# A change to a kernel

A Trainium2 kernel in raw Bass. Each change is traced through the code before it is run; then its result is given, and at the end why.

## The inputs

From the reference program:

~~~python
D_MODEL = 1024
BATCH = 1
SEQ = 512
DEPTH = 1
GRID_W = 64
CTX_LEN = 256
EPS = 1e-6
N_MOD = 6
SSD_EXPAND = 2
D_SSD = SSD_EXPAND * D_MODEL
SSD_HEADDIM = 64
SSD_HEADS = D_SSD // SSD_HEADDIM
SSD_GROUPS = 4
SSD_HPG = SSD_HEADS // SSD_GROUPS
SSD_STATE = 128
SSD_CONV = 3
SSD_CHUNK = 128
D_BC = SSD_GROUPS * SSD_STATE
D_XBC = D_SSD + 2 * D_BC
DT_MIN = 1e-3
DT_MAX = 1e-1
ATT_HEADS = 16
ATT_KV_HEADS = 4
ATT_GROUP = ATT_HEADS // ATT_KV_HEADS
ATT_HEADDIM = 64
WINDOW = 128
ATT_BLOCK = 128
D_Q = ATT_HEADS * ATT_HEADDIM
D_KV = ATT_KV_HEADS * ATT_HEADDIM
ROPE_BASE = 10000.0
D_FF = 2816
FFN_CONV = 3
N_BRANCH = 2
Z0 = 0
XBC0 = Z0 + D_SSD
DT0 = XBC0 + D_XBC
Q0 = DT0 + 2 * SSD_HEADS
K0 = Q0 + D_Q
V0 = K0 + D_KV
G0 = V0 + D_KV
D_IN = G0 + N_BRANCH * D_MODEL
CHUNK = 64
MEM_LEN = 256
NEG = -1e30
FOX_HEAD_DIM = 64
D_FOX = 3 * D_MODEL // 4
FOX_HEADS = D_FOX // FOX_HEAD_DIM
Q_BLOCK = 128
D_S5 = 3 * D_MODEL // 4
S5_GROUP = 16
S5_GROUPS = D_S5 // S5_GROUP
def setup_inputs(seed=0):
    out = dict(first_inputs(seed))
    for name, value in second_inputs(seed + 1).items():
        if name != "x":
            out[name + "_2"] = value
    return out
def setup_inputs(seed=0):
    import zlib
    import numpy as np
    out = dict(_drawn_inputs(seed))
    spreads = {}
    factors = {'ctx': 3.76,
     'b_mod': 5.101,
     'norm1_g': 4.253,
     'norm2_g': 3.496,
     'ssd_conv_b': 8.0,
     'ssd_d': 51.156,
     'ssd_norm_g': 6.457,
     'att_sink': 8.0,
     'ffn_conv_b': 8.0,
     'g_norm_2': 8.0,
     'g_mem_norm_2': 8.0,
     'g_final_2': 8.349,
     'b_merge_2': 41.701,
     'lam_re_2': 64.0,
     'lam_im_2': 64.0,
     'log_step_2': 62.712,
     's5_b_re_2': 64.0,
     's5_b_im_2': 64.0,
     's5_c_re_2': 64.0,
     's5_c_im_2': 64.0,
     'b_glu_2': 64.0}
    for name, (base, spread) in spreads.items():
        noise = np.random.default_rng([zlib.crc32(name.encode()), seed]).standard_normal(out[name].shape)
        drawn = base * np.exp(spread * noise) if base else spread * noise
        out[name] = __import__('jax').numpy.asarray(drawn.astype(out[name].dtype))
    for name, factor in factors.items():
        out[name] = (out[name] * factor).astype(out[name].dtype)
    return out
~~~

## The kernel

This version passes the check below. Parts that the changes do not touch are left out, as marked.

~~~python
from contextlib import ExitStack
import numpy as np
import concourse.bass as bass
from concourse import mybir
ALU = mybir.AluOpType
ACT = mybir.ActivationFunctionType
F32 = mybir.dt.float32
F32R = mybir.dt.float32r
BF16 = mybir.dt.bfloat16
AXX = mybir.AxisListType.X
P = 128
EPS = 1e-6
# ... lines 13 to 16 left out
RAWS = 4
# ... lines 18 to 36 left out
    def wait_ge(self, points):
        for name, v in points:
            if self.seen.get(name, 0) < v:
                self.seen[name] = v
                self.e.wait_ge(self.sems[name], v)
    def here(self):
        return [self.recent]
class Signal:
    def __init__(self, table, sems, sem, name, engine=None, by=1):
        sems[name] = sem
        self.table, self.sem, self.name, self.engine, self.by, self.n = table, sem, name, engine, by, 0
    def mark(self, *events):
        self.n += self.by
        if self.engine is not None:
            self.engine.recent = (self.name, self.n)
        for k in events:
            self.table.points.setdefault(k, []).append((self.name, self.n))
        return self.sem, self.by
# ... lines 55 to 63 left out
        before, self.users[k] = self.users[k], use
# ... lines 65 to 77 left out
    at, done, out = [0] * len(tasks), [0.0] * len(tasks), []
# ... lines 79 to 139 left out
def weighted_mods():
    out, late = [], []
    for j in range(4, 12):
        for n in range(4):
            out.append([("mod", j, n)] + (late.pop(0) if late else []))
# ... lines 145 to 163 left out
def beside_window():
# ... lines 165 to 169 left out
    out.insert(2, (0.0, [("root", "y")]))
# ... lines 171 to 174 left out
def fox_steps():
# ... lines 176 to 190 left out
    for h in range(12):
        t = apply(h)
        out += fill[h] + lag(scores(h + 1) if h < 11 else [], t[:4], 0) + late.get(h, []) + t[4:]
# ... lines 194 to 224 left out
def powers_ops():
    ops = [("a", "first", 0)] + [("a", x, k) for k in (1, 2, 4) for x in ("re", "im")] + [("a", "turn", 0)]
    ops += [("z8", "phase", i) for i in range(3)]
    for tab in ("z8", "q8"):
        ops.append((tab, "first", 0))
# ... lines 230 to 233 left out
def order():
    mod = lambda j: [[("mod", j, n)] for n in range(4)]
    a, b, c, d = mod(2), mod(0), mod(3), mod(1)
    o = [("init",), ("norm1",), ("bring",)] + a[0] + a[1] + [("total", "in"), ("root", "in")] + a[2] + a[3] + [("modt", 2)]
# ... lines 238 to 251 left out
    o += [("qout", 1), ("gate", 0), ("gateout", 0), ("qrot", 0), ("gate", 1), ("gateout", 1), ("qrot", 1), ("gate", 2), ("gateout", 2)]
    first, rest = window_steps()
    o += [s for _, t in first for s in t] + [("gate", 3), ("gateout", 3)] + merge(rest, beside_window())
# ... lines 255 to 265 stand in the diff
    o += sum(([("h2", k)] * (k > 1) + [("duo", ("up", 0), ("up", 22), k)] for k in range(8)), []) + [("mkout", m) for m in range(4)]
    for m in range(22):
        o += [("up", m), ("up", 22 + m), ("act", m)]
    o += sum(([("sums", "x2", m - 1)] * (m > 0) + [("down", m)] + [("memin",)] * (m == 1) for m in range(8)), [])
    o += [("root", "x2"), ("mv", 0, 0), ("total", "x2"), ("mv", 0, 1), ("memback",), ("tmout", "w_mv", 0, 0), ("tmout", "w_mv", 0, 1), ("rms", "x2")]
# ... lines 271 to 296 left out
def gemm_of(s):
# ... lines 298 to 312 left out
    one = {"z": ("w_z", 8, "hT"), "gate": ("w_g", 8, "hT"), "oa": ("w_oa", 8, "qp"), "os": ("w_os", 16, "yp"),
           "wout": ("w_out", 8, "mp"), "up": ("w_up", 8, "h2"), "down": ("w_down", 22, "pr"), "u": ("w_u", 8, "H"),
           "fq": ("w_fqk", 8, "H"), "gf": ("w_gf", 8, "H"), "qm": ("w_qm", 8, "H"), "gm": ("w_gm", 8, "H"),
           "gs": ("w_gs", 8, "H"), "glu": ("w_glu", 6, "yg5"), "out2": ("w_out2", 8, "mp2")}.get(k)
# ... lines 317 to 323 stand in the diff
        return [((gemm_of(x)[0], x[1], 0, 1024), 1024, True) for x in s[1:3]] if s[3] == 0 else []
    if s == ("bring",):
        return [(("w_dt", 0, 0, 512), 512, True), (("w_xbc", 0, 0, 1024), 1024, True)]
# ... lines 327 to 335 left out
class Plan:
    def __init__(self):
        self.order = order()
        self.blocks, self.first, self.upto, self.pair, self.loads = [], {}, [], [], []
        i = 0
        for s in self.order:
            mine = blocks_of(s)
            if mine:
                self.first[s] = len(self.blocks)
                if s[0] == "bring":
                    self.first["dt", 0], self.first["xbc", 0, 0] = len(self.blocks), len(self.blocks) + 1
                if s[0] == "duo":
                    self.first[s[1]], self.first[s[2]] = len(self.blocks), len(self.blocks) + 1
                self.blocks += mine
        for _, _, split in self.blocks:
            self.pair.append(i if split else None)
# ... lines 352 to 355 left out
        for t, s in enumerate(self.order):
            mine = blocks_of(s)
            if mine:
# ... lines 359 to 363 left out
                else:
                    n = max(n, min(self.split_at[more - 1] + 1 if more <= len(self.split_at) else len(self.blocks), base + RAWS - 1))
                load = max(load, n + RAWS, base + RAWS) if t >= start else base
            elif s[0] == "duo" and s[3] == 7:
                n = max(n, min(self.split_at[done + AHEAD - 1] + 1, base + RAWS - 1))
                load = max(load, n + RAWS)
            elif s == ("dtx", 0):
                load = max(load, RAWS)
            elif s == ("dtx", 2):
                n = self.split_at[done + AHEAD - 2] + 1
                load = n + RAWS
# ... lines 375 to 378 left out
        first = [self.first[s] for s in self.order[a:b] if s in self.first]
        lo, hi = min(first) + AHEAD + 1, max(first) + AHEAD + 1
        own = {self.first[s] for s in (("mk", 2), ("mk", 3), ("mv", 1, 0), ("mv", 1, 1)) if s in self.first}
        self.low = ["dve" if lo <= p < hi or p in own else "pool" for p in range(len(self.blocks))]
def program(nc, A, out, plan, before):
    ctx = ExitStack()
    with ctx:
        table, sems = Table(), {}
        def signal(name, engine=None, by=1):
            return Signal(table, sems, ctx.enter_context(nc.semaphore(name)), name, engine, by)
        def at(*event):
            return before.points[event] if before else []
        def slot(ring, use):
            return before.slots[ring, use] if before else 0
        def take(engine, ring, use):
            k, user = ring.take(use)
            if user is not None:
                engine.wait_ge(at("free", ring.name, user))
            return k
        PE, ACTE, DVE, POOL, SP = (Engine(e, sems, n) for e, n in (
            (nc.tensor, "PE"), (nc.scalar, "ACT"), (nc.vector, "DVE"), (nc.gpsimd, "POOL"), (nc.sync, "SP")))
        FOUR = (PE, ACTE, DVE, POOL)
        gemm_done, mod_done, sums_done, turned = (signal(n, PE) for n in ("gemm_done", "mod_done", "sums_done", "turned"))
        ssd_done, scores_done, mixed, s5_done = (signal(n, PE) for n in ("ssd_done", "scores_done", "mixed", "s5_done"))
        w_high, x_high, a_moved, a_func, a_step = (signal(n, ACTE) for n in ("w_high", "x_high", "a_moved", "a_func", "a_step"))
        v_wlow, v_xlow, v_moved, v_made, v_step = (signal(n, DVE) for n in ("v_wlow", "v_xlow", "v_moved", "v_made", "v_step"))
# ... lines 405 to 410 stand in the diff
        vec_in, const_in, row_in, cs_out, y_out, rope_in, x_again, mem_in, spill_out, s5_in, x_back, o_out, k_out, k_in, y5_in, kv_back, hm_out, hm_in = (
            signal(n, by=16) for n in ("vec_in", "const_in", "row_in", "cs_out", "y_out", "rope_in", "x_again", "mem_in",
                                       "spill_out", "s5_in", "x_back", "o_out", "k_out", "k_in", "y5_in", "kv_back", "hm_out", "hm_in"))
        u_out = [signal(f"u_out{i}", by=16) for i in range(2)]
        y5_out = [signal(f"y5_out{i}", by=16) for i in range(2)]
        f_row = [signal(f"f_row{i}", by=16) for i in range(4)]
        swap_in = [signal(f"swap_in{i}", by=16) for i in range(2)]
        u_in = [signal(f"u_in{i}", by=16) for i in range(3)]
        def sbuf(name, shape, kb, dt=F32):
            return nc.alloc_sbuf_tensor_at(name, shape, dt, offset=384 + int(kb * 1024))
# ... lines 421 to 428 left out
        raww = sbuf("raww", [P, RAWS, 1024], 0)
# ... lines 430 to 435 left out
        cs_ = small("cs_", [P, 48])
# ... lines 437 to 467 left out
        st = sbuf("st", [P, 2, 4, 512], 151)
        st0 = [sbuf(f"st0{d}", [P, 512], kb) for d, kb in ((0, 167), (1, 52))]
        csT, ecsT = sbuf("csT", [64, L], 167), sbuf("ecsT", [64, L], 169)
# ... lines 471 to 477 stand in the diff
        csm, wdec, etot = sbuf("csm", [P, 6, 64], 219), sbuf("wdec", [P, 6, 64], 220.5), sbuf("etot", [P, 6, 64], 222)
        lndt = sbuf("lndt", [P, 4, 64], 208)
        csd = A["csd"]
# ... lines 481 to 487 left out
        raw = sbuf("raw", [P, 2, L], 176)
# ... lines 489 to 554 left out
        PAIR = {
            "hT": (lambda k: hT_h[:, k, :], lambda k: hT_l[:, k, :]),
            "qp": (lambda k: qp_h[:, k, :], lambda k: qp_l[:, k, :]),
# ... lines 558 to 573 left out
        def bank(use, ring, wide=1):
            if ring == OLDEST:
                b = min((0, 1, 3, 4, 5, 6, 7), key=lambda j: given[j])
            else:
                i = turn.get(ring, 0)
# ... lines 579 to 621 left out
        NORM = {"in": (sq1, LT, 8, sq1_ring), "mem": (sqm, LC, 8, sqm_ring)}
        for n in ("x1", "x2", "x2f", "x4"):
            NORM[n] = (sq4, L, 8, sq4_ring)
        TOTAL = {"x1": ([accn[:, 0, :]], 4), "x2": ([accn[:, 0, :], accn[:, 1, :]], 4), "x4": ([accn[:, 0, :]], 4), "mem": ([sqm[:, 0, :]], 2)}
# ... lines 626 to 632 left out
        def tensor_program():
# ... lines 634 to 637 left out
            def gemm(s):
# ... lines 639 to 641 left out
                for n, k0 in enumerate(range(0, kt, 8)):
                    p = plan.first[s] + n
                    i = plan.pair[p] % PAIRS
                    kk = min(8, kt - k0)
                    PE.wait_ge(at("split", p))
                    for (t0, t1), b in zip(cols, banks):
                        o = ps[:, b, 0:t1 - t0]
                        for k in range(k0, k0 + kk):
                            c = slice((k - k0) * 128, (k - k0 + 1) * 128)
                            PE.wait_ge(at("pair", x, k))
# ... lines 652 to 656 left out
            def narrow(s, M, x, cols):
# ... lines 658 to 661 left out
                for t0, t1 in cols:
                    o = ps[0:M, bank((s, t0), ring_of_gemms[0]), 0:t1 - t0]
                    for k in range(8):
                        c = slice(k * M, (k + 1) * M)
                        PE.wait_ge(at("pair", x, k))
# ... lines 667 to 670 left out
            def add_up(n, j, names):
                b = bank(("stat", n), {"in": (5,), "mem": ring_of_gemms[0]}.get(n, (7,))) if j == 0 else bank_of(("stat", n))
                for i, name in enumerate(names):
# ... lines 674 to 679 left out
                    last.then_inc(*sums_done.mark(("free", ring.name, (name, j)), *[("sum", n)] * (j == KT - 1 and i == len(names) - 1)))
# ... lines 681 to 687 left out
            def token_major(s):
# ... lines 689 to 697 left out
                for k in range(8):
# ... lines 699 to 701 left out
                    PE.wait_ge(at("pair", x, k))
# ... lines 703 to 706 left out
            for s in plan.order:
# ... lines 708 to 716 left out
                elif k == "total":
# ... lines 718 to 737 left out
                    last.then_inc(*sums_done.mark(("sum", n), *[("free", "sq4", (name, 7)) for name in parts_of(n) if n != "mem"]))
                elif k == "duo":
# ... lines 740 to 746 left out
                    PE.wait_ge(at("pair", gemm_of(two[0])[3], q))
# ... lines 748 to 778 left out
                elif k == "modsum":
                    j = s[1]
                    b = bank(("mod", j), ring_of_gemms[0])
                    PE.wait_ge(at("weighed", j))
# ... lines 783 to 786 left out
                elif k == "mod":
# ... lines 788 to 791 left out
                    PE.wait_ge(at("modulation landed", j, n))
# ... lines 793 to 805 left out
                elif k == "dtx":
# ... lines 807 to 818 left out
                    for q in two:
                        PE.wait_ge(at("pair", "hT", q))
# ... lines 821 to 990 left out
                elif k == "s5k":
                    m = s[1]
                    b = bank(s, OLDEST)
                    PE.wait_ge(at("B by pairs", m))
# ... lines 995 to 1088 left out
        def scalar_program():
            e = ACTE.e
            def split_high(upto):
                while high[0] < len(plan.split_at) and plan.split_at[high[0]] < upto:
                    p = plan.split_at[high[0]]
                    n, i = plan.blocks[p][1], high[0] % PAIRS
                    ACTE.wait_ge(at("landed", p))
                    if high[0] >= PAIRS:
                        ACTE.wait_ge(at("used", plan.split_at[high[0] - PAIRS]))
                    o = halves(i)[:, :, 0:64] if p == plan.first["dt", 0] else whi[:, i, 0:n]
                    x = raww[:, p % RAWS, 0:n]
                    e.copy(o, x.rearrange("p (k c) -> p k c", c=64) if p == plan.first["dt", 0] else x).then_inc(*w_high.mark(("high", p)))
                    high[0] += 1
            high = [0]
            def square(n, k, x, scale=1.0):
                buf, T, _, ring = NORM[n]
                if k == 0 and buf is sq4:
                    before_it = {"x2": "x1", "x2f": "x1", "x4": "x2"}.get(n)
# ... lines 1107 to 1124 left out
            def exp_row(dst, S, sm, event, ready, *drained):
                ACTE.wait_ge(ready)
                e.activation(dst, S, ACT.Exp, bias=sm[:, 1:2], accum_out=sm[:, 2:3]).then_inc(*a_func.mark(event, *drained))
# ... lines 1128 to 1133 stand in the diff
                if k == "init":
                    ACTE.wait_ge(at("vectors"))
                    e.activation(tmp16[:, :], V("c", 0, 16), ACT.Tanh, scale=0.5).then_inc(*a_func.mark(("tanh c",)))
                    ACTE.wait_ge(at("vectors halved"))
                elif k == "norm1":
# ... lines 1139 to 1144 stand in the diff
                    if j not in (2, 4):
                        ACTE.wait_ge(at("modulation turned", {0: 2, 3: 0, 1: 3}.get(j, j - 1)))
                    e.copy((mrow if j < 4 else mrow2)[:, :], ps[:, bank_of(("mod", j)), 0:128]).then_inc(*a_step.mark(("modulation rows", j)))
                elif k == "h1":
                    j = s[1]
                    ACTE.wait_ge(at("h", j))
                    ACTE.wait_ge(at("mod", j))
# ... lines 1152 to 1252 left out
                elif k == "zsum":
# ... lines 1254 to 1259 left out
                    e.dma_start(A["ysc"][:, m, :], yg[:, j, :]).then_inc(*y_out.mark(("y stored", m)))
# ... lines 1261 to 1268 left out
                elif k == "kout":
                    m = s[1]
                    ACTE.wait_ge(at("group read", 2))
                    for t0, t1 in ALL:
                        ACTE.wait_ge(at("gemm", ("k", m), t0))
                        e.copy(kT[:, m - 8, t0:t1], ps[:, bank_of((("k", m), t0)), 0:t1 - t0]).then_inc(
                            *a_moved.mark(("out of", (("k", m), t0)), ("q raw", m)))
# ... lines 1276 to 1279 left out
                elif k == "fence":
                    fence(ACTE, s[1])
                    if s[1] == "two":
                        for j in range(8):
                            ACTE.wait_ge(at("pair", "H", j))
                    else:
                        others(ACTE, s[1])
                    if s[1] == "ssd":
                        ACTE.wait_ge(at("y stored", 15))
                elif k == "qout":
                    m, src = s[1], ("q", s[1])
                    i = take(ACTE, raw_ring, m)
                    ACTE.wait_ge(at("gemm", src, 0))
                    e.mul(raw[:, i, :], ps[:, bank_of((src, 0)), :], 0.125).then_inc(*a_moved.mark(("out of", (src, 0)), ("q raw", m)))
# ... lines 1294 to 1299 left out
                elif k == "qrot" and s[1] < 8:
# ... lines 1301 to 1305 left out
                    for half in (0, 1):
                        r = slice(64 * half, 64 * half + 64)
                        e.copy(qst[m // 2 % 2][2 * (m % 2) + half][r, :], raw[r, slot("raw", m), :]).then_inc(*x_high.mark(("q high", m)))
# ... lines 1309 to 1328 left out
                            ACTE.wait_ge(at("scores", 3 if i < 9 else 7 if i < 12 else 11, j))
                    e.activation(gt[:, i, :], ps[:, bank_of((src, 0)), :], ACT.Tanh, scale=0.5).then_inc(*a_func.mark(("gate made", i), ("out of", (src, 0))))
                elif k == "reload":
# ... lines 1332 to 1337 stand in the diff
                elif k == "ypair":
                    j = s[1]
                    high_part("yp", j, yraw[:, j, :], *at("y back", j // 4))
                elif k == "os":
                    m = s[1]
                    high_part("mp", m, sq[:, m % 2, :], *at("merged", m))
                elif k == "wout":
                    m = s[1]
                    if m == 0:
                        ACTE.wait_ge(at("free", "mp", 6) + at("free", "mp", 7))
# ... lines 1348 to 1365 left out
                elif k == "memload":
                    ACTE.wait_ge(at("gemm", ("oa", 7), 0))
                elif k == "memsq":
                    j = s[1]
                    ACTE.wait_ge(at("memory in"))
                    square("mem", j, hm[:, j, :])
# ... lines 1372 to 1434 left out
                elif k == "fscore":
# ... lines 1436 to 1439 left out
                    exp_row(frow(hb, n), fscores(h, n), smf[:, 4 * hb + n, :], ("fexps", h, n),
                            at("frow max", h, 1 if n == 0 else n), *{0: (), 1: (("out of", ("fscore", h, 0)),)}.get(n, (("out of", s),)))
# ... lines 1442 to 1508 left out
                elif k == "spair":
                    for j in range(6):
                        ACTE.wait_ge(at("pair", "yf2", j))
# ... lines 1512 to 1514 left out
                elif k == "gl":
                    q, m = s[1:]
                    i = take(ACTE, gr_ring, (q, m))
                    if m == 0:
                        for j in range(6):
                            ACTE.wait_ge(at("pair", "ysp", j))
# ... lines 1521 to 1523 left out
                elif k == "join":
                    m = s[1]
                    if m == 0:
                        ACTE.wait_ge(at("gemm", ("glu", 5), 0))
                        for j in range(4):
                            ACTE.wait_ge(at("pair", "ym2", j))
                    high_part("mp2", m, sq[:, m % 2, :], *at("joined", m))
                elif k == "out2":
                    m = s[1]
                    if m == 0:
                        ACTE.wait_ge(at("free", "join", 6) + at("free", "join", 7))
# ... lines 1535 to 1540 left out
                elif s == ("store", 0):
                    ACTE.wait_ge(at("spread", "rms", "x4"))
                    ACTE.wait_ge(at("sum", "x4"))
                    e.copy(accn[:, 1, :], ps[:, bank_of(("rms", "x4")), :]).then_inc(*a_moved.mark(("root copied",)))
# ... lines 1545 to 1551 left out
        def vector_program():
            e = DVE.e
            def split_low(upto):
                while low[0] < min(upto, len(plan.blocks)):
# ... lines 1556 to 1561 left out
                    e.tensor_tensor(wlo[:, i, 0:n], raww[:, p % RAWS, 0:n], whi[:, i, 0:n].bitcast(F32), ALU.subtract).then_inc(
# ... lines 1563 to 1566 left out
            def low_part(x, k, src, *events):
# ... lines 1568 to 1571 left out
                e.tensor_tensor(l, src, h, ALU.subtract).then_inc(*v_xlow.mark(("pair", x, k), *events))
            def inverse_root(n, nb, row, sums, inv, *events):
# ... lines 1574 to 1576 left out
                DVE.wait_ge(at("first root", n))
# ... lines 1578 to 1581 left out
                e.scalar_tensor_tensor(out=r, in0=a, scalar=1.5, in1=r0, op0=ALU.add, op1=ALU.mult).then_inc(*v_made.mark(("root", n)))
            def shifted_low(j):
                DVE.wait_ge(at("high part", "h2", j))
                e.scalar_tensor_tensor(out=h2_l[:, j, :], in0=vt2[:, slot("vt2", j), :], scalar=modS[:, 24 + j, 0:1], in1=h2_h[:, j, :].bitcast(F32),
                                       op0=ALU.add, op1=ALU.subtract).then_inc(*v_xlow.mark(("pair", "h2", j), ("free", "vt2", j)))
            def shifted_low1(j):
                DVE.wait_ge(at("high part", "hT", j))
                DVE.wait_ge(at("mod", j))
                for q, (t0, t1) in enumerate(ALL):
                    last = e.scalar_tensor_tensor(out=hT_l[:, j, t0:t1], in0=hv[:, j % 4, t0:t1], scalar=modS[:, j, q:q + 1],
                                                  in1=hT_h[:, j, t0:t1].bitcast(F32), op0=ALU.add, op1=ALU.subtract)
                    if q == 0:
                        last.then_inc(*v_xlow.mark(("pair", "hT", j)))
                last.then_inc(*v_xlow.mark(("pair", "hT", j), ("free", "hv", j)))
            def rms(n):
# ... lines 1597 to 1602 left out
                if n == "x2":
# ... lines 1604 to 1614 left out
                    e.tensor_tensor(nst[:, 8, 0:4], nst[:, 3, 0:4], nst[:, 3, 4:8], ALU.mult).then_inc(*v_made.mark(("root", "x3")))
# ... lines 1616 to 1709 left out
            def power_step(op, *events):
                name, kind, k = op
                part = lambda t, q, a, b: t[:, q, :, a:b]
                if name == "a" and kind == "first":
# ... lines 1714 to 1730 left out
                else:
                    tab = z8 if name == "z8" else q8
                    if kind == "first":
# ... lines 1734 to 1740 left out
            for t, s in enumerate(plan.order):
                k = s[0]
                split_low(plan.upto[t])
                if k == "init":
                    DVE.wait_ge(at("vectors"))
                    e.memset(cs_[:, :], 0.0).then_inc(*v_made.mark())
                    DVE.wait_ge(at("tanh c"))
                    after_last()
                    e.scalar_tensor_tensor(out=cs_[:, 0:16], in0=tmp16[:, :], scalar=1.0, in1=V("c", 0, 16), op0=ALU.add, op1=ALU.mult).then_inc(
                        *v_made.mark())
                    after_last()
                    e.tensor_scalar(cs_[:, 0:16], cs_[:, 0:16], 0.5, None, ALU.mult).then_inc(*v_made.mark(("silu c",)))
# ... lines 1753 to 1760 left out
                elif k == "norm1":
                    for j in range(1, 8):
                        DVE.wait_ge(at("square", "in", j - 1) + at("square", "in", j))
                        after_last()
                        e.tensor_tensor(acc1[:, :], acc1[:, :] if j > 1 else sq1[:, slot("sq1", ("in", 0)), :],
                                        sq1[:, slot("sq1", ("in", j)), :], ALU.add).then_inc(
# ... lines 1767 to 1777 stand in the diff
                                DVE.wait_ge(at("weighed", j - 1))
                            e.tensor_scalar(so_far, x, c, None, ALU.mult).then_inc(*v_step.mark())
# ... lines 1780 to 1792 stand in the diff
                    DVE.wait_ge(at("modulation turned", j))
                    e.tensor_tensor(modS[:, four, :], ps[:, bank_of(("mod", j)), 128:136].rearrange("p (m s) -> p m s", s=2),
                                    V("bmod", 4 * j, 4).unsqueeze(2).to_broadcast([P, 4, 2]), ALU.add).then_inc(
                        *v_moved.mark(("out of", ("mod", j)), *[("mod", m) for m in range(4 * j, 4 * j + 4)]))
# ... lines 1797 to 1809 left out
                elif k == "hv":
# ... lines 1811 to 1813 left out
                    if j >= 4:
                        DVE.wait_ge(at("free", "hv", j - 4))
# ... lines 1816 to 1875 left out
                elif k == "conv":
                    _, g, i = s
                    for t0, t1 in gemm_of(("xbc", g, i))[4]:
# ... lines 1879 to 1882 left out
                        e.scalar_tensor_tensor(out=dst, in0=th, scalar=1.0, in1=dst, op0=ALU.add, op1=ALU.mult).then_inc(
                            *v_made.mark(("x",) + key, ("free", "sq", ("conv",) + key)))
# ... lines 1885 to 1951 left out
                elif k == "zsum":
# ... lines 1953 to 1955 left out
                    if m == 0:
                        e.tensor_copy(acc[:, :], z).then_inc(*v_made.mark(("free", "sq", ("zgate", m)), ("sum so far", "y", m)))
# ... lines 1958 to 1985 left out
                elif k == "fence":
                    fence(DVE, s[1])
                    if s[1] == "two":
                        DVE.wait_ge(at("x spilled"))
                        DVE.wait_ge(at("memory back"))
                        for j in range(8):
                            DVE.wait_ge(at("pair", "H", j))
                    else:
                        others(DVE, s[1])
                elif k == "qrot":
# ... lines 1996 to 2003 left out
                    e.tensor_tensor(x, x, y, ALU.add).then_inc(*v_made.mark(("rotated", m), ("free", "rt", m)))
# ... lines 2005 to 2041 left out
                elif k == "os":
# ... lines 2043 to 2047 left out
                    if m >= 2:
                        DVE.wait_ge(at("free", "mp", m - 2))
# ... lines 2050 to 2093 left out
                elif k == "memsq" and s[1]:
                    j = s[1]
                    DVE.wait_ge(at("square", "mem", 0) + at("square", "mem", j))
                    if j > 1:
                        DVE.wait_ge(at("added", "mem", j - 1))
                    e.tensor_tensor(sqm[:, 0, :], sqm[:, 0, :], sqm[:, j, :], ALU.add).then_inc(
                        *v_made.mark(("added", "mem", j), *[("squares", "mem")] * (j == 7)))
                elif k == "memh":
                    j = s[1]
                    DVE.wait_ge(at("spread", "rms", "mem"))
                    e.scalar_tensor_tensor(out=hm[:, j, :], in0=hm[:, j, :], scalar=V("gm", j), in1=ps[:, bank_of(("rms", "mem")), 0:LC],
                                           op0=ALU.mult, op1=ALU.mult).then_inc(*v_moved.mark(("memory normed", j), *[("out of", ("rms", "mem"))] * (j == 7)))
                elif k == "down":
                    m = s[1]
                    DVE.wait_ge(at("gemm", s, 0))
                    DVE.wait_ge(at("mod", 47))
# ... lines 2110 to 2181 left out
                elif k == "s5q":
# ... lines 2183 to 2188 left out
                    for par in (0, 1):
                        r = slice(64 * par, 64 * par + 64)
                        e.tensor_copy(bpad[r, :, :, par, :], bbar[r, :, 4 * m:4 * m + 4, :]).then_inc(*v_step.mark(("B by pairs", m)))
# ... lines 2192 to 2290 left out
                elif k == "gfout":
# ... lines 2292 to 2296 left out
                    e.tensor_tensor(yf[:, m, :], x, yf[:, m, :], ALU.mult).then_inc(*v_made.mark(("free", "sq", src)))
# ... lines 2298 to 2311 left out
                elif k == "gmout":
# ... lines 2313 to 2315 left out
                    e.scalar_tensor_tensor(out=ym[:, h, :], in0=sq[:, slot("sq", src), :], scalar=1.0, in1=ps[:, bank_of((src, 0)), :],
                                           op0=ALU.add, op1=ALU.mult).then_inc(*v_moved.mark(("out of", (src, 0)), ("free", "sq", src), ("memory gate", h)))
# ... lines 2318 to 2322 left out
                elif k == "gs":
                    m = s[1]
                    DVE.wait_ge(at("tanh gs", m))
                    e.scalar_tensor_tensor(out=sg5[:, m, :], in0=sq[:, slot("sq", s), :], scalar=1.0, in1=ps[:, bank_of((s, 0)), :],
                                           op0=ALU.add, op1=ALU.mult).then_inc(*v_moved.mark(("out of", (s, 0)), ("free", "sq", s)))
# ... lines 2328 to 2352 left out
                elif k == "join":
# ... lines 2354 to 2356 left out
                    e.tensor_tensor(a, a, c, ALU.add).then_inc(*v_step.mark(("free", "gr", (2, m))))
                    if m >= 2:
                        DVE.wait_ge(at("free", "join", m - 2))
# ... lines 2360 to 2368 left out
                elif k == "store" and s[1] < 5:
                    j = s[1]
                    DVE.wait_ge(at("root copied"))
                    e.scalar_tensor_tensor(out=X2[:, j, :], in0=X2[:, j, :], scalar=V("gf", j), in1=ps[:, bank_of(("rms", "x4")), :],
                                           op0=ALU.mult, op1=ALU.mult).then_inc(*v_made.mark(("result", j)))
        def pool_program():
            e = POOL.e
            low = [0]
            def split_low(upto):
                while low[0] < min(upto, len(plan.blocks)):
# ... lines 2379 to 2387 left out
                    e.tensor_tensor(o, x, h.bitcast(F32), ALU.subtract).then_inc(*p_wlow.mark(("split", p), ("raw free", p)))
            def after_last():
                POOL.wait_ge(POOL.here())
            def first_root(n, nb, row):
# ... lines 2392 to 2394 left out
                if n in ("x1", "x2"):
                    POOL.wait_ge(at("root", n))
            def low_part(x, k, src, *events):
# ... lines 2398 to 2401 left out
                e.tensor_tensor(l, src, h, ALU.subtract).then_inc(*p_xlow.mark(("pair", x, k), *events))
            for t, s in enumerate(plan.order):
# ... lines 2404 to 2423 left out
                elif k == "store" and s[1] >= 5:
                    j = s[1]
                    POOL.wait_ge(at("root copied"))
# ... lines 2427 to 2437 left out
                elif k == "qrot" and s[1] < 8:
# ... lines 2439 to 2441 left out
                    for half in (0, 1):
                        r, o = slice(64 * half, 64 * half + 64), slice(64 - 64 * half, 128 - 64 * half)
                        x = qst[m // 2 % 2][2 * (m % 2) + half]
                        e.tensor_tensor(x[o, :], raw[r, slot("raw", m), :], x[r, :].bitcast(F32), ALU.subtract).then_inc(
# ... lines 2446 to 2499 left out
                elif k == "s5q":
                    m = s[1]
                    pair = lambda q: cc[:, q, 4 * m:4 * m + 4, :].unsqueeze(2).to_broadcast([P, 4, 9, 16])
# ... lines 2503 to 2508 left out
                    e.tensor_tensor(Qc[:, 0], pair(0), a(0), ALU.mult).then_inc(*p_step.mark())
                    after_last()
                    e.tensor_tensor(tmp, pair(1), a(1), ALU.mult).then_inc(*p_step.mark())
                    after_last()
                    e.tensor_tensor(Qc[:, 0], Qc[:, 0], tmp, ALU.add).then_inc(*p_step.mark())
                    e.tensor_tensor(Qc[:, 1], pair(1), a(0), ALU.mult).then_inc(*p_step.mark())
                    after_last()
                    e.tensor_tensor(tmp, pair(0), a(1), ALU.mult).then_inc(*p_step.mark())
# ... lines 2517 to 2533 left out
        def sync_program():
            e = SP.e
            loaded = [0]
            def piece(key):
# ... lines 2538 to 2544 left out
            def turn_halves(m):
                x = raw[:, slot("raw", m), :] if m < 8 else kT[:, m - 8, 0:L]
                i = take(SP, rt_ring, m)
                SP.wait_ge(at("q raw", m))
                for p in range(0, 128, 32):
                    e.dma_start(rt[p ^ 32:(p ^ 32) + 32, i, :], x[p:p + 32, :]).then_inc(*swap_in[i].mark(*[("swapped", m)] * (p == 96)))
            def load_weights(upto):
                while loaded[0] < min(upto, len(plan.blocks)):
# ... lines 2553 to 2555 left out
                    if p >= RAWS:
                        SP.wait_ge(at("raw free", p - RAWS))
                    e.dma_start(raww[:, p % RAWS, 0:n], piece(key)).then_inc(*w_in[p % RAWS].mark(("landed", p)))
            for t, s in enumerate(plan.order):
                k = s[0]
                if k == "init":
                    e.dma_start(vc[:, :], A["vecs"]).then_inc(*vec_in.mark(("vectors",)))
                    for i in (0, 1):
                        four = slice(4 * i, 4 * i + 4)
                        e.dma_start(xin[:, four, 0:L], A["xT"][:, four, :]).then_inc(*x_in[i].mark())
                        e.dma_start(xin[:, four, L:LT], A["ctxT"][:, four, :]).then_inc(*x_in[i].mark(("inputs", i)))
                        if i == 0:
                            e.dma_start(cst[:, :], A["consts"][:, 0:896]).then_inc(*const_in.mark(("constants",)))
                    e.dma_start(rows[:, :], A["rows"]).then_inc(*row_in.mark(("row constants",)))
                elif k == "bring":
                    load_weights(plan.loads[t])
                    for j in (2, 0, 3, 1):
                        for n in range(4):
                            i, w = mod_piece(j, n)
                            e.dma_start(w, piece(("w_mod", (j, n), 0, 1024))).then_inc(*mod_in[i].mark(("modulation landed", j, n)))
# ... lines 2576 to 2591 left out
                elif k == "rope":
                    SP.wait_ge(at("group read", 3) + at("y kept", 3))
                    e.dma_start(rope[:, :, :].rearrange("p a b -> p (a b)"), A["consts"][:, 896:1920]).then_inc(*rope_in.mark(("rope",)))
                elif k == "reload":
                    others(SP, "att")
                    e.dma_start(X[:, :, :], A["xT"]).then_inc(*x_again.mark(("x again",)))
                elif k == "memload":
                    SP.wait_ge(at("gemm", ("oa", 7), 0))
                    e.dma_start(hm[:, :, :], A["memT"]).then_inc(*mem_in.mark(("memory in",)))
# ... lines 2601 to 2605 left out
                elif k == "memout":
                    for j in range(8):
                        SP.wait_ge(at("pair", "hm", j))
                    for i, x in enumerate((hm_h, hm_l)):
                        e.dma_start(A["hsc"][i], x[:, :, :].bitcast(F32)).then_inc(*hm_out.mark(*[("memory kept",)] * i))
                elif k == "memin":
                    SP.wait_ge(at("memory kept"))
                    for m in (18, 19, 20, 21):
                        SP.wait_ge(at("free", "ua", m) + at("free", "ua", 22 + m))
                        SP.wait_ge(at("pair", "pr", m))
                    for i, x in enumerate((hn_h, hn_l)):
                        e.dma_start(x[:, :, :].bitcast(F32), A["hsc"][i]).then_inc(*hm_in.mark(*[("memory again",)] * i))
                elif k == "spill":
                    i = s[1]
                    SP.wait_ge(at("x3", 2 * i + 1))
                    e.dma_start(A["xsc"][:, 2 * i:2 * i + 2, :], X[:, 2 * i:2 * i + 2, :]).then_inc(*spill_out.mark(*[("x spilled",)] * (i == 3)))
                elif k == "s5load":
                    others(SP, "two")
                    SP.wait_ge(at("x spilled"))
                    e.dma_start(braw[:, :, :, :].rearrange("p a b c -> p (a b c)"), A["s5b"]).then_inc(*s5_in.mark())
                    e.dma_start(cc[:, :, :, :].rearrange("p a b c -> p (a b c)"), A["s5c"]).then_inc(*s5_in.mark())
                    e.dma_start(flat(dd5), A["s5dd"]).then_inc(*s5_in.mark(("s5 in",)))
                elif k == "u":
                    m = s[1]
                    SP.wait_ge(at("u", m))
                    e.dma_start(A["ud"][m].rearrange("g c t j -> (g c) (t j)"), uT[:, m % 2, :]).then_inc(*u_out[m % 2].mark(("u stored", m)))
                elif k == "s5u":
# ... lines 2633 to 2636 left out
                    for t in range(8):
                        e.dma_start(u8[16 * t:16 * t + 16, m % 3, :].rearrange("c (g j) -> c g j", j=64),
                                    A["ud"][m, :, :, t, :].rearrange("g c j -> c g j")).then_inc(*u_in[m % 3].mark(*[("u in chunks", m)] * (t == 7)))
                elif k == "s5k":
                    m = s[1]
                    SP.wait_ge(at("kernel out", m))
                    e.dma_start(A["kd"][m], Kt[:, m % 2, :]).then_inc(*k_out.mark(("kernel stored", m)))
# ... lines 2644 to 2648 left out
                    for t in range(8):
                        e.dma_start(Tp[16 * t:16 * t + 16, :, 16 * t:128],
                                    A["kd"][m].rearrange("(g r) c -> r g c", r=16)[:, :, 0:128 - 16 * t]).then_inc(
# ... lines 2652 to 2669 left out
                elif k == "yin":
# ... lines 2671 to 2673 left out
                    e.dma_start(ysv[:, :, :], A["yd"].rearrange("m g c t j -> (g c) m (t j)")).then_inc(*y5_in.mark(("y5 back",)))
                elif k == "xback":
                    others(SP, "glu")
                    SP.wait_ge(at("y5 gated", 5))
                    e.dma_start(X2[:, :, :], A["xsc"]).then_inc(*x_back.mark(("x back",)))
# ... lines 2679 to 2691 left out
def kernel(**inputs):
# ... lines 2693 to 2782 left out
    def build(plan, before):
        nc = _bacc.Bacc("TRN2", target_bir_lowering=False, num_devices=1, dynamic_dma_scratch_size=256)
        A = {}
        for name, x in arr.items():
            A[name] = nc.dram_tensor(f"in_{name}", x.shape, _mybir.dt.float32, kind="ExternalInput").ap()
        for name, shape in (("csd", (4, 2, 2, 32, 128)), ("xsc", (128, 8, 512)), ("hsc", (2, 128, 8, 256)), ("ysc", (128, 16, 512)), ("ud", (6, 8, 16, 8, 64)),
                            ("yd", (6, 8, 16, 8, 64)), ("kd", (6, 128, 128))):
            A[name] = nc.dram_tensor(name, shape, _mybir.dt.float32, kind="Internal").ap()
        out = nc.dram_tensor("out_0", (128, 8, 512), _mybir.dt.float32, kind="ExternalOutput").ap()
        return nc, program(nc, A, out, plan, before)
    plan = Plan()
# ... lines 2794 to 2798 left out
~~~

## The check

Each version is built for the chip and then run in the instruction-level simulator with its race detector on. The run must end, and the outputs must be finite and agree with the reference within bounds. A version can fail by a data race, a semaphore race, a deadlock, NaN or inf, wrong values, a read of memory that it has not written, or a refusal by the build. The simulator fills memory that was never written with NaN and refuses most reads of bytes that still belong to an earlier tile.

## Change 1, to the kernel above

~~~diff
--- before.py
+++ after.py
@@ -255,11 +255,11 @@
     o += [("fence", "att"), ("gate", 15)] + [("qpair", k) for k in range(8)] + [("gateout", 15), ("reload",)]
     mods, end = weighted_mods()
     for m in range(8):
-        o += mods.pop(0) + [("oa", m), ("ypair", 2 * m), ("ypair", 2 * m + 1)]
+        o += (mods.pop(0) if m else []) + [("oa", m), ("ypair", 2 * m), ("ypair", 2 * m + 1)]
     mem = [[("memsq", k) for k in range(8)], [("total", "mem")], [("rms", "mem")]] + [[("memh", k), ("memh", k + 1)] for k in range(0, 8, 2)]
     o += [("memload",)]
     for m in range(8):
-        o += mods.pop(0) + mods.pop(0) + [("os", m)] + {0: mem[0], 2: mem[1], 3: [("root", "mem")], 4: mem[2], 5: mem[3] + mem[4], 6: mem[5] + mem[6]}.get(m, [])
+        o += mods.pop(0) + mods.pop(0) + (mods.pop(0) if m == 7 else []) + [("os", m)] + {0: mem[0], 2: mem[1], 3: [("root", "mem")], 4: mem[2], 5: mem[3] + mem[4], 6: mem[5] + mem[6]}.get(m, [])
     for m in range(8):
         o += mods.pop(0) + [("sums", "x1", m - 1)] * (m > 0) + [("wout", m)]
     o += end[:2] + [("memout",), ("fence", "mix"), ("root", "x1"), ("mk", 0), ("total", "x1"), ("mk", 1), ("modsel", 11), ("modout", 11), ("rms", "x1"), ("mk", 2), ("h2", 0), ("mk", 3), ("h2", 1)]
@@ -317,7 +317,7 @@
     return (one[0], s[1], one[1], one[2], LAT) if one else None
 def blocks_of(s):
     if s[0] == "mod":
-        return [] if s[1] < 4 else [(("w_mod", s[1:], 0, 1024), 1024, False)]
+        return []
     if s[0] == "mv":
         return [(("w_mv", s[1:], 0, 1024), 1024, True)]
     if s[0] == "duo":
@@ -405,6 +405,7 @@
         p_wlow, p_xlow, p_made, p_step = (signal(n, POOL) for n in ("p_wlow", "p_xlow", "p_made", "p_step"))
         w_in = [signal(f"w_in{i}", by=16) for i in range(RAWS)]
         mod_in = [signal(f"mod_in{i}", by=16) for i in range(16)]
+        modr_in = [signal(f"modr_in{i}", by=16) for i in range(3)]
         bc_in = [signal(f"bc_in{i}", by=16) for i in range(4)]
         y_back = [signal(f"y_back{i}", by=16) for i in range(4)]
         x_in = [signal(f"x_in{i}", by=16) for i in range(2)]
@@ -471,7 +472,7 @@
         stt_ = sbuf("stt_", [P, 2, 512], 167)
         ec = sbuf("ec", [P, 4, 2, 8, 128], 171)
         mrow, mrow2 = sbuf("mrow", [P, 128], 203), sbuf("mrow2", [P, 128], 219)
-        weighed = sbuf("weighed", [P, 2, 512], 154)
+        weighed, modr = sbuf("weighed", [P, 2, 512], 154), sbuf("modr", [P, 3, 1024], 158)
         xw = sbuf("xw", [P, 2, 512], 204)
         yg = sbuf("yg", [P, 4, L], 208)
         dt_, la = sbuf("dt_", [P, 6, 64], 216), sbuf("la", [P, 6, 64], 217.5)
@@ -1128,6 +1129,13 @@
             def normalise(x, sm, ready, event):
                 ACTE.wait_ge(ready)
                 e.activation(x, x, ACT.Copy, scale=sm[:, 3:4]).then_inc(*a_step.mark(event))
+            def load_piece(p):
+                j, n = 4 + p // 4, p % 4
+                if p >= 3:
+                    ACTE.wait_ge(at("piece weighed", p - 3))
+                else:
+                    ACTE.wait_ge(at("pair", "qp", 2 * p + 2) + at("pair", "qp", 2 * p + 3))
+                e.dma_start(modr[:, p % 3, :], A["w_mod"][j, n, :, 0:1024]).then_inc(*modr_in[p % 3].mark(("piece landed", p)))
             for t, s in enumerate(plan.order):
                 k = s[0]
                 split_high(plan.upto[t])
@@ -1139,6 +1147,12 @@
                     for j in range(8):
                         ACTE.wait_ge(at("inputs", j // 4))
                         square("in", j, xin[:, j, :])
+                elif k == "oa" and s[1] < 2:
+                    load_piece(s[1] + 1)
+                elif k == "mod" and s[1] >= 4:
+                    p = 4 * s[1] - 16 + s[2]
+                    if 1 <= p < 30:
+                        load_piece(p + 2)
                 elif k == "modt":
                     j = s[1]
                     ACTE.wait_ge(at("modulation", j))
@@ -1332,6 +1346,7 @@
                     ACTE.wait_ge(at("gemm", ("gate", 15), 0))
                     for i in range(4):
                         e.dma_start(yraw[:, 4 * i:4 * i + 4, :], A["ysc"][:, 4 * i:4 * i + 4, :]).then_inc(*y_back[i].mark(("y back", i)))
+                    load_piece(0)
                 elif k == "qpair":
                     j = s[1]
                     high_part("qp", j, qT[:, j, :])
@@ -1767,11 +1782,11 @@
                             *v_made.mark(("free", "sq1", ("in", j)), *[("free", "sq1", ("in", 0))] * (j == 1), *[("squares", "in")] * (j == 7)))
                 elif k == "mod" and s[1] >= 4:
                     _, j, n = s
-                    p = plan.first[s]
-                    DVE.wait_ge(at("landed", p))
+                    p = 4 * j - 16 + n
+                    DVE.wait_ge(at("piece landed", p))
                     for kk in (0, 1):
                         i = 2 * n + kk
-                        x, c = raww[:, p % RAWS, kk * 512:kk * 512 + 512], cs_[:, 2 * i:2 * i + 1]
+                        x, c = modr[:, p % 3, kk * 512:kk * 512 + 512], cs_[:, 2 * i:2 * i + 1]
                         so_far = ps[:, 7, :]
                         if i == 0:
                             if j > 4:
@@ -1780,13 +1795,15 @@
                         elif i < 7:
                             after_last()
                             e.scalar_tensor_tensor(out=so_far, in0=x, scalar=c, in1=so_far, op0=ALU.mult, op1=ALU.add).then_inc(
-                                *v_step.mark(*[("raw free", p)] * kk))
+                                *v_step.mark(*[("piece weighed", p)] * kk))
                         else:
                             after_last()
                             if j >= 6:
                                 DVE.wait_ge(at("modulation", j - 2))
+                            else:
+                                DVE.wait_ge(at("pair", "qp", j - 4))
                             e.scalar_tensor_tensor(out=weighed[:, j % 2, :], in0=x, scalar=c, in1=so_far, op0=ALU.mult, op1=ALU.add).then_inc(
-                                *v_step.mark(("raw free", p), ("weighed", j), *[("out of", ("weighing",))] * (j == 11)))
+                                *v_step.mark(("piece weighed", p), ("weighed", j), *[("out of", ("weighing",))] * (j == 11)))
                 elif k == "modout":
                     j = s[1]
                     four = slice(4 * j, 4 * j + 4)
~~~

### Trace

**Step 1, the hunks.**
- Order: the `oa` loop pops a piece only for m ≥ 1, and the `os` loop pops an extra one at m = 7.
- `blocks_of`: `("mod", j, n)` gives no block for any j, so pieces leave the `raww` ring.
- Signals: three `modr_in` semaphores, stepping by 16.
- Buffers: `modr` [P, 3, 1024] F32 at 158, beside `weighed` at 154.
- ACT: `load_piece(p)`, called at `reload` (p = 0), at `oa` 0 and 1 (p = 1, 2), and at `mod` p for 1 ≤ p < 30 (p + 2).
- DVE: reads `modr[:, p % 3]`, waits on `piece landed`, and marks `piece weighed` instead of `raw free`. For j = 4, 5 it adds a wait on `("pair", "qp", j - 4)` before writing `weighed`.

**Step 2, are all 32 pieces still placed?**
`weighted_mods` appends 8 × 4 = 32 entries. The pops are now 7 in `oa`, 7·2 + 3 = 17 in `os`, and 8 in `wout`, for 32 in all. The old count was 8 + 16 + 8. Piece 0 stands before `oa` 1, piece 6 before `oa` 7, and pieces 7 and 8 before `os` 0. Pieces 21, 22, 23 stand before `os` 7, and piece 24 + m before `wout` m. From `wout` 0 on the sequence equals the old one, so consumers in `wout` and later find the same pieces before them. Each `late` entry travels with its piece.

**Step 3, is every piece loaded once and before its use?**
Calls give 0 at `reload`, 1 at `oa` 0, 2 at `oa` 1, then p = 1 gives 3, and p = 29 gives 31. Pieces 0 to 31 occur once each. Piece 0 is issued before `oa` 0, and DVE reads it before `oa` 1. Piece 1 is issued at `oa` 0 and read before `oa` 2. Piece 2 is issued at `oa` 1 and read before `oa` 3. In the middle, piece 15 is issued at `mod` 13. The last, 31, is issued at `mod` 29, two pieces ahead.

**Step 4, can ACT and DVE wait on each other?**
At `mod` p ACT waits on `("piece weighed", p - 1)`. That mark comes from DVE at `mod` p − 1, which needs the landing of p − 1, issued at `mod` p − 3. For p = 1 it is piece 0, issued at `reload`. For p = 29 it is piece 28, issued at `mod` 26. Every wait points backward in `plan.order`, so these waits form no cycle. The first three loads wait on `qp` pairs from `qpair` steps that stand before `reload`.

**Step 5, slot reuse and the marks.**
Piece 3 overwrites slot 0 after `piece weighed` 0. For n = 0 the first operation is i = 0 with no mark, and i = 1 marks with `[("piece weighed", p)] * kk`. For n = 1 and 2 the marks fall on i = 3 and 5. For n = 3, i = 6 carries none and i = 7 marks. Could the mark precede the kk = 0 read? Each later operation runs `after_last()` first, so the earlier one has finished. Both halves, columns 0:512 and 512:1024, are therefore read before the increment.

**Step 6, semaphore sharing.**
`modr_in[0]` serves pieces 0, 3, 6 up to 30. Can two of its DMAs be in flight together? Load 3 waits on weighing 0, which waited for landing 0 at value 16. Only one is in flight, and value 32 means piece 3 in full. The Trainium skill's DMA page asks for one semaphore per in-flight slot; three slots have three semaphores.

**Step 7, the bytes of `modr`.**
`modr` takes 3 × 4096 B = 12 KiB, so 158 to 170 KiB; `weighed` takes 154 to 158. The `st` buffer (151 to 167), `st0[0]`, `csT`, `ecsT` and `stt_` lie across it, but they belong to the SSD phase, with an `ssd` fence and an `att` fence before these loads. What of `qT`? Its declaration is left out. The waits fit a base of 154 with 2 KiB rows: slot 0 (158–162) is rows 2, 3 and waits for pairs 2, 3; slot 1 waits for 4, 5; slot 2 (166–170) waits for 6, 7.

**Step 8, does the pair event cover both readers of `qT`?**
`high_part("qp", j, qT[:, j, :])` reads it on ACT. The printed `low_part` reads `src` and `h` with a subtract and marks `("pair", x, k)`. Its result depends on the high half, so that mark follows both readings. ACT waits on it before issuing the DMA. For `weighed`, slot 0 at j = 4 waits for pair 0 and slot 1 at j = 5 for pair 1; j ≥ 6 waits for `("modulation", j - 2)`, as before.

**Step 9, does a live buffer of the `oa` to `wout` phases sit in 158 to 170?**
The declarations of `yraw`, `X`, `hm`, `mp` and `sq` are in the omitted lines. No printed line shows an overlap. At the tail, piece 31 is weighed before `wout` 7, while `fence` `mix` and `h2` come later. The fence on DVE follows its last read of `modr`, and that read followed the DMA's landing.

**Step 10, shadowed branches in ACT's chain.**
The new `elif k == "oa" and s[1] < 2` stands early. Did ACT have another `oa` branch? The printed run `reload`, `qpair`, `ypair`, `os`, `wout` has none, and no printed `mod` branch exists either. Lines 1348 to 1365 are left out and follow `wout`.

**Step 11, the weight ring without mod blocks.**
`plan.first[s]` for mod was read in the DVE branch, now replaced by `p = 4 * j - 16 + n`. The `raw free` mark from DVE for those blocks is gone together with the blocks. Every remaining block is splittable, and `split_low` marks `("raw free", p)` for it. `upto` is held by `base + RAWS - 1`, and stretches with no mod pieces (`up`, `down`) already ran in this form. `blocks_of` still gives `os` two blocks for kt = 16. The base computation is in omitted lines.

**Step 12, the source and operands.**
`A["w_mod"][j, n, :, 0:1024]` names the data that key `("w_mod", (j, n), 0, 1024)` named; `piece` is left out. The destination is [128, 1024] F32, with no cast, issued from ACT, which may start DMAs. The DVE operands are one SBUF tensor, one SBUF pointer scalar and one PSUM tensor, as before.

**Step 13, PSUM.**
`ps[:, 7, :]` is now first written after `oa` 0 rather than before it; the bank's earlier release is in omitted lines. The mod banks are held from `modsum` to `modout`. The shift puts no more GEMMs between two pieces: at the `oa`/`os` border it puts fewer. The bank rotation shifts, yet the table is rebuilt from the new order.

**Step 14, weighing.**
No printed line yields a fault. The riskiest new access is the DMA into `modr` slots 0 to 2 over the `qT` rows; `ACTE.wait_ge(at("pair", "qp", 2 * p + 2) + at("pair", "qp", 2 * p + 3))` closes it, and `piece weighed` closes reuse. The residue is an unseen resident of 158 to 170 KiB, which could give a race or a refused read. The forecast is a pass.

Verdict before the run: it passes the check (chance of passing: 81 in 100).

### Result

The version passed the check. It also gave the right result on a Trainium2 chip.

## Why change 1 passed

A near version read memory that it had not written, or went out of bounds:

~~~text
RuntimeError: Attempt to read data for sbuf tensor qT_131 (id: 88) accessed memory that's potentially conflicting with
  - modr_102 (line 421, 
~~~

From that version to this one (the hunks that bear on the fault; 2 others are left out):

~~~diff
--- before.py
+++ after.py
@@ -1134,4 +1134,6 @@
                 if p >= 3:
                     ACTE.wait_ge(at("piece weighed", p - 3))
+                else:
+                    ACTE.wait_ge(at("pair", "qp", 2 * p + 2) + at("pair", "qp", 2 * p + 3))
                 e.dma_start(modr[:, p % 3, :], A["w_mod"][j, n, :, 0:1024]).then_inc(*modr_in[p % 3].mark(("piece landed", p)))
             for t, s in enumerate(plan.order):
@@ -1146,4 +1148,6 @@
                         ACTE.wait_ge(at("inputs", j // 4))
                         square("in", j, xin[:, j, :])
+                elif k == "oa" and s[1] < 2:
+                    load_piece(s[1] + 1)
                 elif k == "mod" and s[1] >= 4:
                     p = 4 * s[1] - 16 + s[2]
@@ -1295,7 +1299,4 @@
                     else:
                         others(ACTE, s[1])
-                    if s[1] == "att":
-                        for p in range(3):
-                            load_piece(p)
                     if s[1] == "ssd":
                         ACTE.wait_ge(at("y stored", 15))
@@ -1346,4 +1347,5 @@
                     for i in range(4):
                         e.dma_start(yraw[:, 4 * i:4 * i + 4, :], A["ysc"][:, 4 * i:4 * i + 4, :]).then_inc(*y_back[i].mark(("y back", i)))
+                    load_piece(0)
                 elif k == "qpair":
                     j = s[1]
~~~

The riskiest access is the DMA into `modr`. It holds 12 KiB from 158, and the message shows that it shares bytes with `qT`.

`high_part("qp", j, qT[:, j, :])` and the low part still read `qT` in the `qpair` steps, after the `att` fence. Here `load_piece(0)` stands in the `reload` branch, and pieces 1 and 2 stand at `oa` 0 and 1. Each first waits on `at("pair", "qp", 2 * p + 2) + at("pair", "qp", 2 * p + 3)`: pairs 2 and 3, 4 and 5, 6 and 7. With `qT` rows of 2 KiB from 154, an inferred base, those are exactly the rows under the three slots. Later loads wait on `("piece weighed", p - 3)`.

The near version ran `for p in range(3): load_piece(p)` at the `att` fence, with no wait for p < 3. The DMAs were issued before the `qpair` reads. The message reports a read of `qT` on memory conflicting with `modr`; it names neither the piece nor the reading instruction, likely a `qpair` read.

The deciding rule is the checker's, as read from the message: most reads of a tensor's bytes are refused once another tensor has written them, until the first tensor writes them again. The printed code supplies the order. The added `("pair", "qp", j - 4)` wait guards `weighed` in the same way. No run shows that wait removed alone (not run).

The trace in hindsight. The forecast was right. Steps 7 and 8 decided it, by matching each slot to the `qp` pairs that its load waits for.

Step 13 is false: "The shift puts no more GEMMs between two pieces". Formerly pieces 8 and 9 both stood before `os` 0 with none between them. Now 7 and 8 stand before `os` 0 and 9 before `os` 1, so `os` 0 lies between 8 and 9.

Step 7's base of 154 for `qT` was inferred. The near version's message confirms that `qT` and `modr` overlap, not the exact base. Steps 9, 10, 11 and 13 leaned on left-out lines: other residents of 158 to 170, an earlier `oa` branch, the ring's base and the release of bank 7. The pass shows no fault from them in the simulator, and the chip gave the right result.

To carry over. When a DMA prefetch goes into a buffer laid over one that is still being read, match each slot's bytes to the rows beneath and check that the first load of each slot waits for every reader of those rows, since a phase fence may stand before those readers.
